# A change to a kernel

A Trainium2 kernel in Tile. Each change is traced through the code before it is run; then its result is given, and at the end why.

## The inputs

From the reference program:

~~~python
D_MODEL = 2048
BATCH = 1
SEQ = 256
DEPTH = 2
HEAD_DIM = 128
ROPE_THETA = 10000.0
Q_BLK = 128
NSA_HEADS = 8
NSA_KV_HEADS = 2
NSA_GROUP = NSA_HEADS // NSA_KV_HEADS
CMP_LEN = 32
CMP_STRIDE = 16
SEL_LEN = 64
SEL_TOPK = 16
WIN = 512
SEL_FORCE = 1.0e4
SB_HEADS = 8
DIFF_HEADS = 8
LAMBDA_STD = 0.1
N_EVEN = (DEPTH + 1) // 2
N_ODD = DEPTH // 2
DEEPNORM_ALPHA = (2.0 * DEPTH) ** 0.25
DEEPNORM_BETA = (8.0 * DEPTH) ** -0.25
LN_EPS = 1e-5
RMS_EPS = 1e-5
A_Q = NSA_HEADS * HEAD_DIM
A_KV = NSA_KV_HEADS * HEAD_DIM
A_GATES = 3 * NSA_HEADS
B_W = SB_HEADS * HEAD_DIM
EVEN_SIZES = (A_Q, A_KV, A_KV, A_KV, A_KV, A_KV, A_KV, A_GATES, A_Q, B_W, B_W, B_W, B_W)
EVEN_IN = A_Q + 6 * A_KV + A_GATES + A_Q + 4 * B_W
EVEN_OUT = A_Q + B_W
C_W = DIFF_HEADS * 2 * HEAD_DIM
ODD_SIZES = (C_W, C_W, C_W, C_W)
ODD_IN = 4 * C_W
ODD_OUT = C_W
kernel_name = 'hybrid_nsa_stickbreak_diffattn_deepnorm'
_drawn_inputs = setup_inputs
def setup_inputs(seed: int = 0) -> dict:
    key = jax.random.key(seed)
    k = jax.random.split(key, 24)
    nrm = lambda kk, shape, sc: jax.random.normal(kk, shape, jnp.float32) * sc
    d = HEAD_DIM
    return {
        'x': nrm(k[0], (BATCH, SEQ, D_MODEL), 1.0),
        'ev_w_in': nrm(k[1], (N_EVEN, D_MODEL, EVEN_IN), D_MODEL ** -0.5),
        'ev_pe_k': nrm(k[2], (N_EVEN, CMP_LEN, d), 0.1),
        'ev_pe_v': nrm(k[3], (N_EVEN, CMP_LEN, d), 0.1),
        'ev_w1_k': nrm(k[4], (N_EVEN, CMP_LEN * d, d), (CMP_LEN * d) ** -0.5),
        'ev_w2_k': nrm(k[5], (N_EVEN, d, d), d ** -0.5),
        'ev_w1_v': nrm(k[6], (N_EVEN, CMP_LEN * d, d), (CMP_LEN * d) ** -0.5),
        'ev_w2_v': nrm(k[7], (N_EVEN, d, d), d ** -0.5),
        'ev_w_out': nrm(k[8], (N_EVEN, EVEN_OUT, D_MODEL), EVEN_OUT ** -0.5 * DEEPNORM_BETA),
        'ev_ln_g': 1.0 + nrm(k[9], (N_EVEN, D_MODEL), 0.02),
        'ev_ln_b': nrm(k[10], (N_EVEN, D_MODEL), 0.02),
        'od_w_in': nrm(k[11], (N_ODD, D_MODEL, ODD_IN), D_MODEL ** -0.5),
        'od_lq1': nrm(k[12], (N_ODD, d), LAMBDA_STD),
        'od_lk1': nrm(k[13], (N_ODD, d), LAMBDA_STD),
        'od_lq2': nrm(k[14], (N_ODD, d), LAMBDA_STD),
        'od_lk2': nrm(k[15], (N_ODD, d), LAMBDA_STD),
        'od_gn_g': 1.0 + nrm(k[16], (N_ODD, DIFF_HEADS * 2 * d), 0.02),
        'od_w_out': nrm(k[17], (N_ODD, ODD_OUT, D_MODEL), ODD_OUT ** -0.5 * DEEPNORM_BETA),
        'od_ln_g': 1.0 + nrm(k[18], (N_ODD, D_MODEL), 0.02),
        'od_ln_b': nrm(k[19], (N_ODD, D_MODEL), 0.02),
    }
def setup_inputs(seed=0):
    import zlib
    import numpy as np
    out = dict(_drawn_inputs(seed))
    spreads = {}
    factors = {'ev_pe_k': 8.0,
     'ev_pe_v': 8.0,
     'ev_w1_k': 7.295,
     'ev_w2_k': 7.713,
     'ev_ln_g': 2.714,
     'od_lq1': 3.571,
     'od_lk1': 3.935,
     'od_lq2': 5.347,
     'od_lk2': 5.36,
     'od_gn_g': 8.0,
     'od_ln_g': 2.843,
     'od_ln_b': 2.913}
    for name, (base, spread) in spreads.items():
        noise = np.random.default_rng([zlib.crc32(name.encode()), seed]).standard_normal(out[name].shape)
        drawn = base * np.exp(spread * noise) if base else spread * noise
        out[name] = __import__('jax').numpy.asarray(drawn.astype(out[name].dtype))
    for name, factor in factors.items():
        out[name] = (out[name] * factor).astype(out[name].dtype)
    return out
~~~

## The kernel

This version passes the check below.

~~~python
import math
from contextlib import ExitStack
import numpy as np
import concourse.bass as bass
import concourse.tile as tile
from concourse import mybir
from concourse._compat import with_exitstack
F32 = mybir.dt.float32
F32R = mybir.dt.float32r
AF = mybir.ActivationFunctionType
ALU = mybir.AluOpType
P = 128
SEQ = 256
DM = 2048
NK = DM // P
HD = 128
NT = SEQ // P
SCALE = HD ** -0.5
BIG = 1.0e30
ALPHA = 4.0 ** 0.25
LN_EPS = 1e-5
RMS_EPS = 1e-5
LAMBDA_INIT = 0.8 - 0.6 * math.exp(-0.3)
NCMP = 15
STACK = 64 + NCMP
N_WARM = 9
LIMIT = 2
_SIZES = (1024, 256, 256, 256, 256, 256, 256, 24, 1024, 1024, 1024, 1024, 1024)
_NAMES = ("qa", "kc", "vc", "ks", "vs", "kw", "vw", "ga", "gate_a", "qb", "kb", "vb", "gate_b")
_OFF = dict(zip(_NAMES, np.cumsum((0,) + _SIZES[:-1]).tolist()))
EV_WS = (["kc", "vc", "ks", "kw"], "qa", "qb", "kb", "gate_a", "gate_b")
EV_XS_W = 390
_CW = (("cosq", 256), ("sinq", 256), ("cosk", 256), ("sink", 256), ("mpos", 256), ("mneg", 256),
       ("mcmp", 30), ("rowv", 2), ("ident", 128))
_CO = {}
_o = 0
for _n, _w in _CW:
    _CO[_n] = (_o, _w)
    _o += _w
NCST = _o
def _constants():
    pos = np.arange(SEQ, dtype=np.float32)
    inv = np.float32(10000.0) ** (-np.arange(0, HD, 2, dtype=np.float32) / np.float32(HD))
    ang = (pos[:, None] * inv[None, :]).astype(np.float32)
    cos = np.cos(ang).T.astype(np.float32)
    sin = np.sin(ang).T.astype(np.float32)
    c = np.zeros((P, NCST), np.float32)
    def put(name, a):
        o, w = _CO[name]
        c[:, o:o + w] = a
    cc = np.concatenate([cos, cos], 0)
    ss = np.concatenate([sin, -sin], 0)
    put("cosq", cc * np.float32(-SCALE))
    put("sinq", ss * np.float32(-SCALE))
    put("cosk", cc)
    put("sink", ss)
    q = np.arange(P)[:, None]
    k = np.arange(P)[None, :]
    z = np.zeros((P, P), np.float32)
    put("mpos", np.concatenate([z, np.where(k > q, BIG, 0.0)], 1))
    put("mneg", np.concatenate([z, np.where(k >= q, -BIG, 0.0)], 1))
    t = np.arange(SEQ).reshape(NT, P).T[:, :, None]
    n = np.arange(NCMP)[None, None, :]
    put("mcmp", np.where(16 * n + 31 > t, BIG, 0.0).reshape(P, 30))
    put("rowv", np.where(t[:, :, 0] >= 31, 1.0, 0.0))
    put("ident", np.eye(P))
    return c
@with_exitstack
def hybrid_trunk(ctx: ExitStack, tc: tile.TileContext, a):
    nc = tc.nc
    PS = bass.MemoryType.PSUM
    cpool = ctx.enter_context(tc.tile_pool(name="cpool", bufs=1))
    wpool = ctx.enter_context(tc.tile_pool(name="wpool", bufs=1))
    upool = ctx.enter_context(tc.tile_pool(name="upool", bufs=1))
    work = ctx.enter_context(tc.tile_pool(name="work", bufs=1))
    small = ctx.enter_context(tc.tile_pool(name="small", bufs=4))
    pp = ctx.enter_context(tc.tile_pool(name="pp", bufs=1, space=PS))
    NU = 28
    NW = 12
    def unit(name, shape, dt=F32):
        return upool.tile([P] + list(shape), dt, tag="unit", bufs=NU, name=name)
    def wk(name, shape, parts=P, dt=F32):
        return work.tile([parts] + list(shape), dt, tag="w", bufs=NW, name=name)
    def acc(name):
        return pp.tile([P, 512], F32, tag="acc", bufs=4, name=name)
    def ps_s(name):
        return pp.tile([P, 512], F32, tag="m", bufs=4, name=name)
    def ps_t(name):
        return pp.tile([P, 512], F32, tag="m", bufs=4, name=name)
    def ps_o(name):
        return pp.tile([P, 512], F32, tag="m", bufs=4, name=name)
    zero = cpool.tile([P, 512], mybir.dt.bfloat16, name="zero")
    nc.vector.memset(zero, 0.0)
    idle = ps_o("idle")
    for _ in range(N_WARM):
        nc.tensor.matmul(idle, zero[:, :P], zero, start=True, stop=True)
    def split(h, l, src):
        nc.scalar.copy(h, src)
        nc.vector.tensor_sub(l, src, h.bitcast(F32))
    def mm3(o, lhs, rhs, start, stop):
        (ah, al), (bh, bl) = lhs, rhs
        nc.tensor.matmul(o, ah, bh, start=start, stop=False, skip_group_check=True)
        nc.tensor.matmul(o, ah, bl, start=False, stop=False, skip_group_check=True)
        nc.tensor.matmul(o, al, bh, start=False, stop=stop, skip_group_check=True)
    def raw_tile(n):
        return wpool.tile([P, 2048], F32, tag="wr", bufs=3, name="wr")[:, :n]
    def part(name, n):
        return wpool.tile([P, 1024], F32R, tag=name, bufs=4, name=name)[:, :n]
    def unit_part(name, n):
        return unit(name, [1024], F32R)[:, :n]
    def load_split(src, n, alloc=part, pieces=None, m=1):
        raw = raw_tile(n)
        if not pieces:
            nc.sync.dma_start(raw, src)
        out = []
        for s in range(2):
            h, l = alloc("wh", n // 2), alloc("wl", n // 2)
            w = n // 2 // m
            for j in range(m):
                d = slice((m * s + j) * w, (m * s + j + 1) * w)
                if pieces:
                    pieces(m * s + j)
                    nc.sync.dma_start(raw[:, d], src[:, d])
                split(h[:, j * w:(j + 1) * w], l[:, j * w:(j + 1) * w], raw[:, d])
            out.append((h, l))
        return out
    staged = []
    def tick():
        for g in staged[:LIMIT]:
            if next(g, g) is g:
                staged.remove(g)
    def drain():
        while staged:
            tick()
    def ws_block(src, ps, xx, low_first):
        parts = load_split(src.rearrange("p k c -> p (k c)"), 2048)
        h, l = ([z.rearrange("p (k c) -> p k c", c=P) for z in zs] for zs in zip(*parts))
        runs = [(h, ps, slice(0, 2 * SEQ)), (l, ps[:, :SEQ], slice(0, SEQ))]
        if low_first:
            runs.reverse()
        for r, (w, o, cs) in enumerate(runs):
            for k in range(NK):
                nc.tensor.matmul(o, w[k // 8][:, k % 8], xx(k)[:, cs], start=(r + k == 0), stop=(r == 1 and k == NK - 1),
                                 skip_group_check=True)
    def ws_pair(src, i, name, xx):
        out = wk("wsum", [2, SEQ])
        for c in range(2):
            ps = acc(f"{name}{c}")
            ws_block(src[i + c], ps, xx, c == 1)
            nc.scalar.copy(out[:, c], ps[:, SEQ:])
            nc.vector.tensor_add(out[:, c], out[:, c], ps[:, :SEQ])
            tick()
        return out
    def xs_parts(src, w, kc, alloc=part, pieces=None, m=1):
        return load_split(src[:, 4 * kc:4 * kc + 4, :].rearrange("p k c -> p (k c)"), 4 * w, alloc, pieces, m)
    def xs_mm(o, t, parts, half, k0, w, xh, xl, start, stop, c0=0):
        h, l = (p.rearrange("p (k c) -> p k c", c=w) for p in parts[half])
        s = slice(t * P, (t + 1) * P)
        cs = slice(c0, c0 + o.shape[1])
        for j in range(2):
            k = k0 + 2 * half + j
            nc.tensor.matmul(o, xh(k)[:, s], h[:, j, cs], start=(start and j == 0), stop=False)
            nc.tensor.matmul(o, xh(k)[:, s], l[:, j, cs], start=False, stop=False)
            nc.tensor.matmul(o, xl(k)[:, s], h[:, j, cs], start=False, stop=(stop and j == 1))
    def xs_group(src, w, name, xh, xl):
        ps = [acc(f"{name}{t}") for t in range(NT)]
        for kc in range(4):
            parts = xs_parts(src, w, kc)
            for t, half in [(t, half) for t in range(NT) for half in range(2)]:
                xs_mm(ps[t][:, :w], t, parts, half, 4 * kc, w, xh, xl, kc + half == 0, kc + half == 4)
            tick()
        return ps
    def xs_apart(src, name, xh, xl, in_units, orders, ready, n_last=1, m=1):
        parts = [None] * 4
        for t in range(NT):
            n = n_last if t == NT - 1 else 1
            for c in range(n):
                w = 512 // n
                ps = acc(f"{name}{t}{c}")
                for i, kc in enumerate(orders[t]):
                    if parts[kc] is None:
                        parts[kc] = xs_parts(src, 512, kc, unit_part if kc in in_units else part, m=m)
                    for half in range(2):
                        xs_mm(ps[:, :w], t, parts[kc], half, 4 * kc, 512, xh, xl, i + half == 0, i + half == 4, c * w)
                    tick()
                ready(t, c * w, ps[:, :w])
    cst = cpool.tile([P, NCST], F32, name="cst")
    sml = cpool.tile([P, 112], F32, name="sml")
    def C(name):
        o, w = _CO[name]
        return cst[:, o:o + w]
    def new_lhs(name):
        return [unit(f"{name}{i}", [2, 2, SEQ], F32R) for i in range(8)]
    def lhs_of(parts):
        return [lambda k, j=j: parts[k // 2][:, k % 2, j, :] for j in range(2)]
    def both_of(parts):
        return lambda k: parts[k // 2][:, k % 2].rearrange("p j t -> p (j t)")
    def two(parts, j, i):
        return parts[i][:, :, j, :]
    xT = new_lhs("xT")
    xh, xl = lhs_of(xT)
    xx = both_of(xT)
    xraw = [unit("xraw", [4, SEQ]) for _ in range(4)]
    def load_x(i, k, n):
        nc.sync.dma_start(xraw[i][:, k:k + n], a["xT"][:, 4 * i + k:4 * i + k + n, :])
    def split_x(i, k, n):
        xr = xraw[i][:, k:k + n]
        m = min(n, 2)
        for j in range(0, n, m):
            u, b = divmod(4 * i + k + j, 2)
            split(two(xT, 0, u)[:, b:b + m], two(xT, 1, u)[:, b:b + m], xr[:, j:j + m])
    def first_groups(srcs, w):
        ps = [[acc(f"ev0_{t}") for t in range(NT)], [ps_o(f"ev1_{t}") for t in range(NT)]]
        for kc in range(4):
            n = 1 if kc == 0 else 2
            raws = [raw_tile(4 * w) for _ in srcs]
            for k0 in range(0, 4, n):
                load_x(kc, k0, n)
                if k0 % 2 == 0:
                    hl = [(part("wh", 2 * w), part("wl", 2 * w)) for _ in srcs]
                for g, src in enumerate(srcs):
                    begin = kc + k0 + g == 0
                    (nc.scalar if begin else nc.sync).dma_start(
                        raws[g][:, k0 * w:(k0 + n) * w],
                        src[:, 4 * kc + k0:4 * kc + k0 + n, :].rearrange("p k c -> p (k c)"))
                    if begin:
                        nc.scalar.preload_act_table_set("natural_log_exp_and_others")
                split_x(kc, k0, n)
                for g in range(len(srcs)):
                    h, l = (z[:, (k0 % 2) * w:(k0 % 2 + n) * w] for z in hl[g])
                    split(h, l, raws[g][:, k0 * w:(k0 + n) * w])
                    for t in range(NT):
                        s = slice(t * P, (t + 1) * P)
                        for j in range(n):
                            k = 4 * kc + k0 + j
                            o, cs = ps[g][t][:, :w], slice(j * w, (j + 1) * w)
                            nc.tensor.matmul(o, xh(k)[:, s], h[:, cs], start=(k == 0), stop=False)
                            nc.tensor.matmul(o, xh(k)[:, s], l[:, cs], start=False, stop=False)
                            nc.tensor.matmul(o, xl(k)[:, s], h[:, cs], start=False, stop=(k == NK - 1))
        return ps
    first = first_groups([a["ev_xs"][0], a["ev_xs"][1]], EV_XS_W)
    ident = C("ident")
    rst1 = cpool.tile([P, 2, 256], F32, name="rst1")
    rst0 = cpool.tile([P, 2, 128], F32, name="rst0")
    for r in (rst1, rst0):
        nc.gpsimd.memset(r, 1.0)
        nc.gpsimd.memset(r[:, :, r.shape[2] - 1:], 0.0)
    rst = (rst0, rst1)
    nlam = cpool.tile([P, 1], F32, name="nlam")
    gn1 = cpool.tile([P, NK], F32, name="gn1")
    def load_constants():
        nc.sync.dma_start(cst, a["cst"])
        nc.sync.dma_start(sml, a["sml"])
        lqk = wk("lqk", [4, HD])
        nc.sync.dma_start(lqk, bass.AP(tensor=a["lqk"].tensor, offset=a["lqk"].offset, ap=[[0, P], [HD, 4], [1, HD]]))
        lsum = cpool.tile([P, 4], F32, name="lsum")
        ljunk = wk("ljunk", [HD])
        for i in range(2):
            nc.vector.scalar_tensor_tensor(ljunk, lqk[:, 2 * i], 1.0, lqk[:, 2 * i + 1], op0=ALU.mult, op1=ALU.mult,
                                           accum_out=lsum[:, i:i + 1])
        nc.scalar.activation(lsum[:, 2:4], lsum[:, 0:2], AF.Exp)
        nc.vector.scalar_tensor_tensor(nlam, lsum[:, 3:4], LAMBDA_INIT, lsum[:, 2:3], op0=ALU.subtract, op1=ALU.subtract)
        nc.vector.tensor_scalar(gn1, sml[:, 64:80], 1.0 - LAMBDA_INIT, None, op0=ALU.mult)
    def rope(ps, cos, sin, out):
        t1 = wk("rope1", [2, SEQ])
        t2 = wk("rope2", [2, SEQ])
        bc = lambda x: x[:, None, :].to_broadcast([x.shape[0], 2, SEQ])
        nc.vector.tensor_mul(t1, ps, bc(cos))
        nc.vector.tensor_mul(t2[0:64], ps[64:128], bc(sin[64:128]))
        nc.vector.tensor_mul(t2[64:128], ps[0:64], bc(sin[0:64]))
        nc.vector.tensor_add(out, t1, t2)
    def log_sigmoid_parts(g, w, tag):
        e = wk(tag, [512])[:, :w]
        nc.scalar.activation(e, g, AF.Abs)
        nc.scalar.activation(e, e, AF.Exp, scale=-1.0)
        nc.scalar.activation(e, e, AF.Ln, bias=1.0)
        return e
    def sigmoid_from(g, w):
        e = log_sigmoid_parts(g, w, "sg_e")
        nc.vector.scalar_tensor_tensor(e, g, 0.0, e, op0=ALU.min, op1=ALU.subtract)
        nc.scalar.activation(e, e, AF.Exp)
        return e
    def silu(g, w):
        e = sigmoid_from(g, w)
        s = wk("silu", [512])[:, :w]
        nc.vector.tensor_mul(s, e, g)
        return s
    def rsqrt(out, v, n, name):
        y = small.tile([P, n], F32, name=name + "y")
        u = small.tile([P, n], F32, name=name + "u")
        nc.scalar.activation(y, v, AF.Ln)
        nc.scalar.activation(y, y, AF.Exp, scale=-0.5)
        nc.vector.tensor_mul(u, y, y)
        nc.vector.tensor_mul(u, u, v)
        nc.vector.tensor_scalar(u, u, -0.5, 1.5, op0=ALU.mult, op1=ALU.add)
        nc.vector.tensor_mul(out, u, y)
    def softmax_rows(ps, n, mask, name):
        sm = wk(name, [2, 256])
        st = small.tile([P, 6], F32, name=name + "st")
        for c in range(2):
            nc.vector.tensor_tensor_reduce(out=sm[:, c, :n], in0=ps[:, c, :], in1=mask[:, 256 - n:], op0=ALU.add,
                                           op1=ALU.min, scale=1.0, scalar=3.0e38, accum_out=st[:, c:c + 1])
        for c in range(2):
            nc.scalar.activation(sm[:, c, :n], sm[:, c, :n], AF.Exp, scale=-1.0, bias=st[:, c:c + 1],
                                 accum_out=st[:, 2 + c:3 + c])
        nc.vector.reciprocal(st[:, 4:6], st[:, 2:4])
        return sm, st[:, 4:6]
    def transposed(p, t, ps):
        for k in range(t + 1):
            o = (t + k) * P
            nc.tensor.transpose(ps[:, o:o + P], p[:, k * P:(k + 1) * P], ident)
    def add_pv(o, v, pT, start, stop):
        nc.tensor.matmul(o, v(0), pT[:, 0:256], start=start, stop=False, skip_group_check=True)
        nc.tensor.matmul(o[:, P:], v(1), pT[:, 256:384], start=False, stop=stop, skip_group_check=True)
    ws, xs = a["ev_ws"], a["ev_xs"]
    vsw = [unit(f"vsw{i}", [NT, 512], F32R) for i in range(2)]
    vb = [unit(f"vb{i}", [NT, 512]) for i in range(2)]
    gat = cpool.tile([P, NT, 24], F32, name="gat")
    for g in range(4):
        if g == 2:
            load_constants()
        ps = first[g] if g < 2 else xs_group(xs[g], EV_XS_W, f"ev{g}_", xh, xl)
        for t in range(NT):
            if g == 0:
                s = sigmoid_from(ps[t][:, :24], 24)
                nc.vector.tensor_copy(gat[:, t], s)
            c0 = 24 if g == 0 else 0
            while c0 < EV_XS_W:
                d = EV_XS_W * g + c0 - 24
                n = min(EV_XS_W - c0, 512 - d % 512)
                dst = slice(d % 512, d % 512 + n)
                if d < 512:
                    split(vsw[0][:, t, dst], vsw[1][:, t, dst], ps[t][:, c0:c0 + n])
                else:
                    nc.scalar.copy(vb[d // 512 - 1][:, t, dst], ps[t][:, c0:c0 + n])
                c0 += n
    gv = gat.rearrange("p t (h b) -> p t h b", b=3)
    gcmp = cpool.tile([P, NT, 8], F32, name="gcmp")
    nc.vector.tensor_mul(gcmp, gv[:, :, :, 0], C("rowv")[:, :, None].to_broadcast([P, NT, 8]))
    kvT = unit("kvT", [2, 2, SEQ])
    for i in range(2):
        ps = ws_pair(ws, 2 * i, f"kc{i}", xx)
        nc.scalar.copy(kvT[:, i], ps)
    kr = [unit(f"kr{i}", [2, 2, SEQ], F32R) for i in range(2)]
    for i in range(2):
        ps = ws_pair(ws, 4 + 2 * i, f"kr{i}", xx)
        k = wk("kr", [2, SEQ])
        rope(ps, C("cosk"), C("sink"), k)
        split(kr[0][:, :, i, :], kr[1][:, :, i, :], k)
    kcmpT = cpool.tile([P, 2, NCMP], F32, name="kcmpT")
    vcmp = cpool.tile([STACK, 2, HD], F32R, name="vcmp")
    pcTs = unit("pcT", [2, 2 * SEQ], F32R)
    pcT = [pcTs[:STACK, j] for j in range(2)]
    for z in (vcmp.rearrange("p h n -> p (h n)"), *pcT):
        nc.vector.tensor_copy(z, zero[:STACK, :z.shape[1]])
    made = set()
    def compress(i):
        blk = unit("blk", [32, 30])
        base = kvT[:, i, 0, 0:1]
        src = bass.AP(tensor=base.tensor, offset=base.offset,
                      ap=[list(base.ap[0]), [1, 32], [SEQ, 2], [16, NCMP]])
        pe = sml[:, 32 * i:32 * i + 32]
        nc.vector.tensor_add(blk.rearrange("p l (h n) -> p l h n", h=2), src,
                             pe[:, :, None, None].to_broadcast([P, 32, 2, NCMP]))
        w1s = []
        def load_w1(c):
            w1s.append([unit("w1", [8, HD]) for _ in range(2)])
            for j in range(2):
                nc.sync.dma_start(w1s[c][j], a["w1"][i, :, 16 * c + 8 * j:16 * c + 8 * j + 8, :])
        yield
        load_w1(0)
        yield
        load_w1(1)
        ps = ps_s("cmp1")
        for c, w1 in enumerate(w1s):
            for l2 in range(16):
                l = 16 * c + l2
                j = l % 4
                nc.tensor.matmul(ps[32 * j:32 * j + 30, :HD], blk[:, l, :], w1[l2 // 8][:, l2 % 8, :],
                                 start=(l < 4), stop=(l >= 28), skip_group_check=True)
        hs = wk("cmph", [HD])
        h4 = wk("cmph4", [4, HD], 30)
        for j in range(4):
            nc.vector.tensor_copy(h4[:, j], ps[32 * j:32 * j + 30, :HD])
        nc.vector.tensor_add(h4[:, 0:2], h4[:, 0:2], h4[:, 2:4])
        nc.vector.tensor_add(h4[:, 0], h4[:, 0], h4[:, 1])
        e = h4[:, 2]
        nc.scalar.activation(e, h4[:, 0], AF.Abs)
        nc.scalar.activation(e, e, AF.Exp, scale=-1.0)
        nc.scalar.activation(e, e, AF.Ln, bias=1.0)
        nc.vector.scalar_tensor_tensor(e, h4[:, 0], 0.0, e, op0=ALU.min, op1=ALU.subtract)
        nc.scalar.activation(e, e, AF.Exp)
        nc.vector.tensor_mul(hs[:30], h4[:, 0], e)
        for _ in range(2):
            yield
        pt = ps_t("cmpt")
        nc.tensor.transpose(pt[:, :30], hs[:30], ident[:30, :30])
        hT = wk("cmphT", [30])
        nc.vector.tensor_copy(hT, pt[:, :30])
        w2 = wk("w2", [HD])
        nc.sync.dma_start(w2, a["w2"][i])
        yield
        ps2 = ps_s("cmp2")
        if i == 0:
            nc.tensor.matmul(ps2[:, :30], w2, hT, start=True, stop=True)
            nc.vector.tensor_copy(kcmpT.rearrange("p h n -> p (h n)"), ps2[:, :30])
        else:
            for h in range(2):
                nc.tensor.matmul(ps2[:NCMP, h * HD:(h + 1) * HD], hT[:, h * NCMP:(h + 1) * NCMP], w2,
                                 start=True, stop=True)
            v = vcmp.rearrange("p h n -> p (h n)")
            split(v[0:NCMP], v[64:64 + NCMP], ps2[:NCMP, :256])
            nc.scalar.copy(v[32:32 + NCMP], ps2[:NCMP, :256])
        made.add(i)
    oT = new_lhs("oT")
    hold = {}
    def held(i):
        if i // 2 not in hold:
            hold[i // 2] = unit("hold", [4, SEQ])
        return hold[i // 2][:, 2 * (i % 2):2 * (i % 2) + 2]
    def nsa_proj(i):
        ps = ws_pair(ws, 8 + 2 * i, f"qa{i}", xx)
        qc = wk("qc", [2, SEQ])
        nc.scalar.activation(qc, ps, AF.Copy, scale=-SCALE)
        qr = wk("qr", [2, SEQ])
        rope(ps, C("cosq"), C("sinq"), qr)
        qs = unit("qs", [2, 2, SEQ], F32R)
        split(qs[:, 0], qs[:, 1], qr)
        return qc, qs
    def nsa_attn(i, qc, qs):
        while 0 not in made:
            yield
        kv = i // 2
        sc = ps_s("sc")
        scv = sc[:, :60].rearrange("p (h t n) -> p h t n", h=2, t=NT)
        for h in range(2):
            for t in range(NT):
                nc.tensor.matmul(scv[:, h, t, :], qc[:, h, t * P:(t + 1) * P], kcmpT[:, kv, :], start=True, stop=True)
        pc = small.tile([P, 4, NCMP], F32, name="pc", bufs=2)
        stc = small.tile([P, 12], F32, name="stc")
        m2 = C("mcmp")[:, None, :].to_broadcast([P, 2, 30])
        nc.vector.tensor_add(pc.rearrange("p (h t) n -> p h (t n)", h=2), sc[:, :60].rearrange("p (h x) -> p h x", h=2), m2)
        bc4 = lambda x: x[:, :, None].to_broadcast([P, 4, NCMP])
        nc.vector.tensor_reduce(stc[:, 0:4], pc, op=ALU.min, axis=mybir.AxisListType.X)
        nc.vector.tensor_sub(pc, pc, bc4(stc[:, 0:4]))
        nc.scalar.activation(pc, pc, AF.Exp, scale=-1.0)
        nc.vector.tensor_reduce(stc[:, 4:8], pc, op=ALU.add, axis=mybir.AxisListType.X)
        nc.vector.reciprocal(stc[:, 8:12], stc[:, 4:8])
        nc.vector.tensor_mul(stc[:, 8:12].rearrange("p (h t) -> p h t", h=2),
                             stc[:, 8:12].rearrange("p (h t) -> p h t", h=2),
                             gcmp[:, :, 2 * i:2 * i + 2].rearrange("p t h -> p h t"))
        nc.vector.tensor_mul(pc, pc, bc4(stc[:, 8:12]))
        def scores(h):
            hh = 2 * i + h
            out = []
            for t in range(NT):
                n = (t + 1) * P
                s = ps_s("ss")[:, :2 * n].rearrange("p (b n) -> p b n", b=2)
                mm3(s, [qs[:, j, h, t * P:(t + 1) * P] for j in range(2)], [z[:, kv, :, :n] for z in kr], True, True)
                p, r = softmax_rows(s, n, C("mpos"), "sm")
                nc.vector.tensor_mul(r, r, gv[:, t, hh, 1:3])
                for b in range(2):
                    nc.vector.tensor_scalar(p[:, b, :n], p[:, b, :n], r[:, b:b + 1], None, op0=ALU.mult)
                out.append(p)
            return out
        def turned(h, p):
            p0, p1 = ps_t("pT0").rearrange("p (b q) -> p b q", b=2), ps_t("pT1")[:, :256].rearrange("p (b q) -> p b q", b=2)
            for b in range(2):
                nc.tensor.transpose(p0[:, b, :P], p[0][:, b, :P], ident)
                nc.tensor.transpose(p0[:, b, P:], p[1][:, b, :P], ident)
                nc.tensor.transpose(p1[:, b], p[1][:, b, P:], ident)
            split(pk0[0][:, :, h], pk0[1][:, :, h], p0)
            split(pk1[0][:, :, h], pk1[1][:, :, h], p1)
        p0 = scores(0)
        yield
        yield
        tc_ = ps_t("tcmp")
        for x in range(4):
            nc.tensor.transpose(tc_[:NCMP, x * P:(x + 1) * P], pc[:, x, :], ident)
        pT = pcT[i % 2]
        split(pT[0:NCMP], pT[32:32 + NCMP], tc_[:NCMP, :])
        nc.scalar.copy(pT[64:64 + NCMP], tc_[:NCMP, :])
        pk0 = [unit(f"pk0{j}", [2, 2, SEQ], F32R) for j in range(2)]
        pk1 = [wk(f"pk1{j}", [2, 2, P], P, F32R) for j in range(2)]
        turned(0, p0)
        p1 = scores(1)
        yield
        yield
        turned(1, p1)
        yield
        while 1 not in made:
            yield
        po = ps_o("po")
        late = po.rearrange("p (h t) -> p h t", h=2)[:, :, P:]
        v = lambda k, b: [z[:, k, b * 256 + kv * HD:b * 256 + (kv + 1) * HD] for z in vsw]
        for b in range(2):
            mm3(po, v(0, b), [z[:, b].rearrange("p h q -> p (h q)") for z in pk0], b == 0, False)
            mm3(late, v(1, b), [z[:, b] for z in pk1], False, False)
        nc.tensor.matmul(po, vcmp[:, kv], pT, start=False, stop=True, skip_group_check=True)
        po = po.rearrange("p (h t) -> p h t", h=2)
        nc.scalar.copy(held(i), po)
    def sb_proj(i):
        ps = ws_pair(ws, 16 + 2 * i, f"qb{i}", xx)
        qb = wk("qc", [2, SEQ])
        nc.scalar.activation(qb, ps, AF.Copy, scale=SCALE)
        ps = ws_pair(ws, 24 + 2 * i, f"kb{i}", xx)
        kb = wk("qr", [2, SEQ])
        nc.scalar.copy(kb, ps)
        ks = unit("ks", [2, 2, SEQ], F32R)
        split(ks[:, 0], ks[:, 1], kb)
        q1 = wk("q1", [2, 2, P], P, F32R)
        split(q1[:, 0], q1[:, 1], qb[:, :, P:])
        return qb, kb, q1, ks
    def sb_attn(i, qb, kb, q1, ks):
        a = []
        for t in range(NT):
            n = (t + 1) * P
            zp = ps_s("sz")[:, :2 * n]
            for h in range(2):
                o = zp[:, h * n:(h + 1) * n]
                if t == 0:
                    nc.tensor.matmul(o, qb[:, h, :P], kb[:, h, :P], start=True, stop=True)
                else:
                    mm3(o, [q1[:, j, h] for j in range(2)], [ks[:, j, h] for j in range(2)], True, True)
            z = wk("sbz", [512])[:, :2 * n]
            z3 = z.rearrange("p (h n) -> p h n", h=2)
            nc.vector.tensor_add(z3, zp.rearrange("p (h n) -> p h n", h=2),
                                 C("mneg")[:, None, 256 - n:].to_broadcast([P, 2, n]))
            e = log_sigmoid_parts(z, 2 * n, "sbe")
            nc.vector.scalar_tensor_tensor(e, z, 0.0, e, op0=ALU.max, op1=ALU.add)
            cum = wk("sbc", [512])[:, :2 * n]
            nc.vector.tensor_tensor_scan(cum[:, ::-1], rst[t].rearrange("p h n -> p (h n)")[:, ::-1], e[:, ::-1], 0.0,
                                         op0=ALU.mult, op1=ALU.add)
            nc.vector.tensor_sub(z, z, cum)
            nc.scalar.activation(z, z, AF.Exp)
            a.append(z3)
        yield
        yield
        aT = []
        for h in range(2):
            pT = ps_t(f"pTb{h}")
            for t in range(NT):
                transposed(a[t][:, h], t, pT)
            pTs = wk(f"pTs{h}", [384])
            nc.scalar.copy(pTs, pT[:, :384])
            aT.append(pTs)
        yield
        po = ps_o("po").rearrange("p (h t) -> p h t", h=2)
        for h in range(2):
            hh = 2 * i + h
            v = lambda k: vb[hh // 4][:, k, hh % 4 * HD:(hh % 4 + 1) * HD]
            add_pv(po[:, h, :], v, aT[h], True, True)
        nc.scalar.copy(held(4 + i), po)
    def gate_pair(i):
        ps = ws_pair(ws, 32 + 2 * i, f"gate{i}", xx)
        s = silu(ps.rearrange("p c t -> p (c t)"), 512)
        nc.vector.tensor_mul(s, s, held(i).rearrange("p c t -> p (c t)"))
        split(two(oT, 0, i), two(oT, 1, i), s.rearrange("p (c t) -> p c t", c=2))
    steps = [(nsa_proj, nsa_attn, i) for i in range(4)] + [(sb_proj, sb_attn, i) for i in range(4)]
    for n, (proj, attn, i) in enumerate(steps):
        now = proj(i)
        if n < 2:
            staged.append(compress(n))
        if n == 0:
            first = now
        elif n == 1:
            staged.append(attn(0, *first))
            staged.append(attn(1, *now))
        else:
            staged.append(attn(i, *now))
    for i in range(8):
        gate_pair(i)
    def cols(halves, c):
        return halves[c // 2][:, c % 2 * 512:(c % 2 + 1) * 512]
    def load_gb(g_src, b_src):
        gb = []
        for src in (g_src, b_src):
            us = [unit("lngb", [1024]) for _ in range(2)]
            for j in range(2):
                nc.sync.dma_start(us[j], src[j * 1024:(j + 1) * 1024].partition_broadcast(P))
            gb.append(us)
        return gb
    def out_layer(wout, lhs, resid, name, finish, g=None, n_last=1):
        oh, ol = lhs_of(lhs)
        stats = [small.tile([P, 8, 6], F32, name=f"bn{t}", bufs=2) for t in range(NT)]
        count = [0] * NT
        def ready(c, t, c0, ps):
            n = ps.shape[1]
            r = cols(resid[t], c)[:, c0:c0 + n]
            nc.vector.scalar_tensor_tensor(r, r, ALPHA, ps, op0=ALU.mult, op1=ALU.add)
            nc.vector.bn_stats(stats[t][:, count[t]], r)
            count[t] += 1
            end = c == 3 and c0 + n == 512
            if end:
                mv = small.tile([P, 8], F32, name="mv")
                nc.vector.bn_aggr(mv[:, 0:2], stats[t][:, :count[t]])
                mean, var, y, ve, u, rstd, nmr = (mv[:, j:j + 1] for j in range(7))
                nc.scalar.activation(y, var, AF.Ln, bias=eps)
                nc.vector.tensor_scalar(ve, var, LN_EPS, None, op0=ALU.add)
                nc.scalar.activation(y, y, AF.Exp, scale=-0.5)
                nc.vector.scalar_tensor_tensor(u, y, ve, y, op0=ALU.mult, op1=ALU.mult)
                nc.vector.scalar_tensor_tensor(nmr, mean, -1.0, y, op0=ALU.mult, op1=ALU.mult)
                nc.vector.tensor_scalar(u, u, -0.5, 1.5, op0=ALU.mult, op1=ALU.add)
                nc.vector.tensor_mul(nmr, nmr, u)
                nc.vector.tensor_mul(rstd, u, y)
            if g is not None:
                nc.vector.tensor_mul(r, r, cols(g, c)[:, c0:c0 + n])
            if end:
                f = finish(t, rstd, nmr)
                next(f)
                staged.append(f)
        for c in range(3):
            ps = xs_group(wout[c], 512, f"{name}{c}_", oh, ol)
            for t in range(NT):
                ready(c, t, 0, ps[t])
        xs_apart(wout[3], f"{name}3_", oh, ol, (0, 1), ((0, 1, 2, 3), (2, 3, 0, 1)),
                 lambda t, c0, ps: ready(3, t, c0, ps), n_last)
    eps = cpool.tile([P, 1], F32, name="eps")
    nc.vector.memset(eps, LN_EPS)
    resid = []
    for t in range(NT):
        x = [unit(f"x{t}", [1024]) for _ in range(2)]
        for j in range(2):
            nc.sync.dma_start(x[j], a["x"][t * P:(t + 1) * P, j * 1024:(j + 1) * 1024])
        resid.append(x)
    yT = new_lhs("yT")
    def normalise(t, scale, bias):
        for c in range(4):
            r = cols(resid[t], c)
            nc.scalar.activation(r, r, AF.Identity, scale=scale, bias=bias)
        yield
        ts = slice(t * P, (t + 1) * P)
        for c in range(4):
            pt = ps_t("yt")
            y = wk("yt", [4, P])
            for k in range(4):
                nc.tensor.transpose(pt[:, k * P:(k + 1) * P], cols(resid[t], c)[:, k * P:(k + 1) * P], ident)
            for k in range(4):
                j = 4 * c + k
                nc.vector.tensor_scalar(y[:, k], pt[:, k * P:(k + 1) * P], sml[:, 80 + j:81 + j], sml[:, 96 + j:97 + j],
                                        op0=ALU.mult, op1=ALU.add)
            for j in range(2):
                split(two(yT, 0, 2 * c + j)[:, :, ts], two(yT, 1, 2 * c + j)[:, :, ts], y[:, 2 * j:2 * j + 2])
            yield
    out_layer(a["ev_wo"], oT, resid, "eo", normalise)
    yh, yl = lhs_of(yT)
    yy = both_of(yT)
    ws, xs = a["od_ws"], a["od_xs"]
    v1 = [[unit(f"v1_{g}", [NT, 512], F32R) for _ in range(2)] for g in range(4)]
    xs_apart(xs[0], "odv0_", yh, yl, (2, 3), ((0, 1, 2, 3),) * 2, lambda t, c0, ps: split(*[z[:, t] for z in v1[0]], ps), m=2)
    def scale_resid(g, b):
        for c in range(4):
            for t in range(NT):
                r = cols(resid[t], c)
                nc.vector.tensor_mul(r, r, cols(g, c))
                nc.vector.tensor_add(r, r, cols(b, c))
                yield
    staged.append(scale_resid(*load_gb(a["ev_g"], a["ev_b"])))
    for g in range(1, 4):
        ps = xs_group(xs[g], 512, f"odv{g}_", yh, yl)
        for t in range(NT):
            split(*[z[:, t] for z in v1[g]], ps[t])
    o1 = []
    rms = cpool.tile([P, 8, NT], F32, name="rms")
    def diff_proj(h):
        ps = ws_pair(ws, 4 * h, f"q{h}", yy)
        q = wk("qr", [2, SEQ])
        rope(ps, C("cosq"), C("sinq"), q)
        ps = ws_pair(ws, 4 * h + 2, f"k{h}", yy)
        k = wk("qc", [2, SEQ])
        rope(ps, C("cosk"), C("sink"), k)
        ks = unit("ks", [2, 2, SEQ], F32R)
        split(ks[:, 0], ks[:, 1], k)
        q1 = wk("q1", [2, 2, P], P, F32R)
        split(q1[:, 0], q1[:, 1], q[:, :, P:])
        return q, k, q1, ks
    def diff_attn(h, q, k, q1, ks):
        yield
        ps_ = []
        for t in range(NT):
            n = (t + 1) * P
            s = ps_s("sd")[:, :2 * n].rearrange("p (b n) -> p b n", b=2)
            for c in range(2):
                if t == 0:
                    nc.tensor.matmul(s[:, c], q[:, c, :P], k[:, c, :P], start=True, stop=True)
                else:
                    mm3(s[:, c], [q1[:, j, c] for j in range(2)], [ks[:, j, c] for j in range(2)], True, True)
            p, r = softmax_rows(s, n, C("mpos"), "sm")
            nc.vector.tensor_mul(r[:, 1:2], r[:, 1:2], nlam)
            nc.scalar.activation(p[:, 1, :n], p[:, 1, :n], AF.Copy, scale=r[:, 1:2])
            nc.vector.scalar_tensor_tensor(p[:, 0, :n], p[:, 0, :n], r[:, 0:1], p[:, 1, :n], op0=ALU.mult, op1=ALU.add)
            ps_.append(p[:, 0])
        yield
        yield
        aT = ps_t("aT")
        for t in range(NT):
            transposed(ps_[t], t, aT)
        aTs = [wk(f"aTs{j}", [384], P, F32R) for j in range(2)]
        split(*aTs, aT[:, :384])
        yield
        po = ps_o("po").rearrange("p (t e) -> p t e", t=NT)
        vv = lambda kt: [z[:, kt, (h % 2) * 256:(h % 2) * 256 + 256] for z in v1[h // 2]]
        aa = lambda j: [z[:, j * P:(j + 1) * P] for z in aTs]
        mm3(po[:, 0], aa(0), vv(0), True, True)
        mm3(po[:, 1], aa(1), vv(0), True, False)
        mm3(po[:, 1], aa(2), vv(1), False, True)
        if h % 2 == 0:
            o1.append(unit("o1", [NT, 512]))
        o = o1[-1][:, :, (h % 2) * 256:(h % 2) * 256 + 256]
        nc.vector.tensor_copy(o, po)
        ss = small.tile([P, NT], F32, name="ss")
        for t in range(NT):
            sq = wk("sq", [256])
            nc.scalar.activation(sq, po[:, t], AF.Square, accum_out=ss[:, t:t + 1])
        nc.vector.tensor_scalar(ss, ss, 1.0 / 256.0, RMS_EPS, op0=ALU.mult, op1=ALU.add)
        rsqrt(rms[:, h], ss, NT, "rms")
    for h in range(8):
        staged.append(diff_attn(h, *diff_proj(h)))
    oT = new_lhs("oT1")
    def gate_group(g):
        ps = xs_group(xs[4 + g], 512, f"odg{g}_", yh, yl)
        sg = []
        for t in range(NT):
            s = silu(ps[t], 512)
            for j in range(2):
                sl = slice(j * 256, j * 256 + 256)
                nc.vector.scalar_tensor_tensor(s[:, sl], o1[g][:, t, sl], rms[:, 2 * g + j, t:t + 1], s[:, sl],
                                               op0=ALU.mult, op1=ALU.mult)
            sg.append(s)
        return sg
    def gate_out(g, sg):
        yield
        for j in range(2):
            pt = ps_t("ot").rearrange("p (b t) -> p b t", b=2)
            for b in range(2):
                for t in range(NT):
                    c = 2 * j + b
                    nc.tensor.transpose(pt[:, b, t * P:(t + 1) * P], sg[t][:, c * P:(c + 1) * P], ident)
            for b in range(2):
                c = 2 * j + b
                gs = gn1[:, 4 * g + c:4 * g + c + 1]
                h, l = (two(oT, z, 2 * g + j)[:, b] for z in range(2))
                nc.scalar.activation(h, pt[:, b], AF.Copy, scale=gs)
                nc.vector.scalar_tensor_tensor(l, pt[:, b], gs, h.bitcast(F32),
                                               op0=ALU.mult, op1=ALU.subtract)
    for g in range(4):
        staged.append(gate_out(g, gate_group(g)))
    drain()
    g, b = load_gb(a["od_g"], a["od_b"])
    def store(t, scale, bias):
        last = t == NT - 1
        us = [None] * 4
        if last:
            us = [None, ps_s("u1"), ps_s("u2"), ps_t("u3")]
            diag = wk("diag", [P])
            for c in range(1, 4):
                nc.tensor.matmul(us[c], ident, cols(b, c), start=True, stop=False)
            nc.vector.tensor_scalar(diag, ident, bias, None, op0=ALU.mult)
            for c in range(1, 4):
                nc.tensor.matmul(us[c], diag, cols(g, c), start=False, stop=True)
        yield
        for c in range(4):
            r = cols(resid[t], c)
            u = us[c]
            if u is None:
                u = wk("u", [512])
                nc.vector.scalar_tensor_tensor(u, cols(g, c), bias, cols(b, c), op0=ALU.mult, op1=ALU.add)
            n = 256 if last and c in (0, 3) else 512
            for j in range(0, 512, n):
                nc.vector.scalar_tensor_tensor(r[:, j:j + n], r[:, j:j + n], scale, u[:, j:j + n],
                                               op0=ALU.mult, op1=ALU.add)
                nc.sync.dma_start(a["out"][t * P:(t + 1) * P, c * 512 + j:c * 512 + j + n], r[:, j:j + n])
            yield
    out_layer(a["od_wo"], oT, resid, "oo", store, g, 2)
    drain()
def _layout(x, ev_w_in, ev_pe_k, ev_pe_v, ev_w1_k, ev_w2_k, ev_w1_v, ev_w2_v, ev_w_out, ev_ln_g, ev_ln_b,
            od_w_in, od_lq1, od_lk1, od_lq2, od_lk2, od_gn_g, od_w_out, od_ln_g, od_ln_b):
    f = lambda z: np.ascontiguousarray(np.asarray(z))
    def grouped(w, width):
        n = w.shape[1] // width
        return f(w.reshape(NK, P, n, width).transpose(2, 1, 0, 3))
    x = np.asarray(x)[0]
    w = np.asarray(ev_w_in)[0]
    col = lambda n: w[:, _OFF[n]:_OFF[n] + _SIZES[_NAMES.index(n)]]
    ws_cols = [col(n) for n in ("kc", "vc", "ks", "kw", "qa", "qb", "kb", "gate_a", "gate_b")]
    xs_cols = [col(n) for n in ("ga", "vs", "vw", "vb")]
    wo = np.asarray(od_w_in)[0]
    q, k, v, g = (wo[:, i * DM:(i + 1) * DM] for i in range(4))
    qk = np.concatenate([q.reshape(DM, 8, 256), k.reshape(DM, 8, 256)], axis=2).reshape(DM, 2 * DM)
    return {
        "x": f(x),
        "xT": f(x.T.reshape(NK, P, SEQ).transpose(1, 0, 2)),
        "cst": _constants(),
        "sml": f(np.concatenate([np.asarray(ev_pe_k)[0].T, np.asarray(ev_pe_v)[0].T,
                                 np.asarray(od_gn_g)[0].reshape(NK, P).T,
                                 np.asarray(ev_ln_g)[0].reshape(NK, P).T,
                                 np.asarray(ev_ln_b)[0].reshape(NK, P).T], axis=1)),
        "lqk": f(np.concatenate([np.asarray(z) for z in (od_lq1, od_lk1, od_lq2, od_lk2)], axis=0)),
        "ev_ws": grouped(np.concatenate(ws_cols, axis=1), P),
        "ev_xs": grouped(np.concatenate(xs_cols, axis=1), EV_XS_W),
        "w1": f(np.stack([np.asarray(z)[0].reshape(32, P, HD).transpose(1, 0, 2) for z in (ev_w1_k, ev_w1_v)])),
        "w2": f(np.stack([np.asarray(z)[0] for z in (ev_w2_k, ev_w2_v)])),
        "ev_wo": grouped(np.asarray(ev_w_out)[0], 512),
        "ev_g": f(np.asarray(ev_ln_g)[0]),
        "ev_b": f(np.asarray(ev_ln_b)[0]),
        "od_ws": grouped(qk, P),
        "od_xs": grouped(np.concatenate([v, g], axis=1), 512),
        "od_wo": grouped(np.asarray(od_w_out)[0], 512),
        "od_g": f(np.asarray(od_ln_g)[0]),
        "od_b": f(np.asarray(od_ln_b)[0]),
    }
def build(arrays):
    import concourse.bacc as bacc
    nc = bacc.Bacc("TRN2", target_bir_lowering=False, num_devices=1)
    aps = {n: nc.dram_tensor(f"in_{n}_dram", v.shape, mybir.dt.from_np(v.dtype), kind="ExternalInput").ap()
           for n, v in arrays.items()}
    aps["out"] = nc.dram_tensor("out_0_dram", (SEQ, DM), F32, kind="ExternalOutput").ap()
    with tile.TileContext(nc) as tc:
        hybrid_trunk(tc, aps)
    return nc
def kernel(**inputs):
    from concourse.bass_utils import run_bass_kernel_spmd as run
    arrays = _layout(**inputs)
    nc = build(arrays)
    r = run(nc, [{f"in_{n}_dram": v for n, v in arrays.items()}], core_ids=[0])
    return r.results[0]["out_0_dram"].reshape(1, SEQ, DM)
~~~

## The check

Each version is built for the chip and then run in the instruction-level simulator with its race detector on. The run must end, and the outputs must be finite and agree with the reference within bounds. A version can fail by a data race, a semaphore race, a deadlock, NaN or inf, wrong values, a read of memory that it has not written, or a refusal by the build. The simulator fills memory that was never written with NaN and refuses most reads of bytes that still belong to an earlier tile. Tile gives a tile its slot at its first write; tiles of one tag take their slots in the order in which the code first writes them, while other ready work may be reordered; a deadlock over slots is found when the kernel is built.

## Change 1, to the kernel above

~~~diff
--- before.py
+++ after.py
@@ -75,12 +75,15 @@
     work = ctx.enter_context(tc.tile_pool(name="work", bufs=1))
     small = ctx.enter_context(tc.tile_pool(name="small", bufs=4))
     pp = ctx.enter_context(tc.tile_pool(name="pp", bufs=1, space=PS))
-    NU = 28
-    NW = 12
+    NU = 27
+    NW = 10
+    NPT = 3
     def unit(name, shape, dt=F32):
         return upool.tile([P] + list(shape), dt, tag="unit", bufs=NU, name=name)
     def wk(name, shape, parts=P, dt=F32):
         return work.tile([parts] + list(shape), dt, tag="w", bufs=NW, name=name)
+    def ptile(name):
+        return work.tile([P, 2, 3 * P], F32, tag="pt", bufs=NPT, name=name)
     def acc(name):
         return pp.tile([P, 512], F32, tag="acc", bufs=4, name=name)
     def ps_s(name):
@@ -305,6 +308,11 @@
                                  accum_out=st[:, 2 + c:3 + c])
         nc.vector.reciprocal(st[:, 4:6], st[:, 2:4])
         return sm, st[:, 4:6]
+    def turned(src, dst, part):
+        for i in (2 * part, 2 * part + 1):
+            for j in range(4):
+                a, b = slice(32 * i, 32 * i + 32), slice(32 * j, 32 * j + 32)
+                nc.scalar.copy(dst[b, :, a], src[a, :, b])
     def transposed(p, t, ps):
         for k in range(t + 1):
             o = (t + k) * P
@@ -452,7 +460,7 @@
         nc.vector.tensor_mul(pc, pc, bc4(stc[:, 8:12]))
         def scores(h):
             hh = 2 * i + h
-            out = []
+            out = ptile("p")
             for t in range(NT):
                 n = (t + 1) * P
                 s = ps_s("ss")[:, :2 * n].rearrange("p (b n) -> p b n", b=2)
@@ -460,19 +468,23 @@
                 p, r = softmax_rows(s, n, C("mpos"), "sm")
                 nc.vector.tensor_mul(r, r, gv[:, t, hh, 1:3])
                 for b in range(2):
-                    nc.vector.tensor_scalar(p[:, b, :n], p[:, b, :n], r[:, b:b + 1], None, op0=ALU.mult)
-                out.append(p)
+                    nc.vector.tensor_scalar(out[:, b, t * P:t * P + n], p[:, b, :n], r[:, b:b + 1], None, op0=ALU.mult)
+            flat = out.rearrange("p b x -> p (b x)")
+            nc.vector.transpose(flat, flat)
             return out
-        def turned(h, p):
-            p0, p1 = ps_t("pT0").rearrange("p (b q) -> p b q", b=2), ps_t("pT1")[:, :256].rearrange("p (b q) -> p b q", b=2)
-            for b in range(2):
-                nc.tensor.transpose(p0[:, b, :P], p[0][:, b, :P], ident)
-                nc.tensor.transpose(p0[:, b, P:], p[1][:, b, :P], ident)
-                nc.tensor.transpose(p1[:, b], p[1][:, b, P:], ident)
-            split(pk0[0][:, :, h], pk0[1][:, :, h], p0)
-            split(pk1[0][:, :, h], pk1[1][:, :, h], p1)
+        def turn(p):
+            q = ptile("pT")
+            for part in range(2):
+                turned(p.rearrange("p b (s c) -> p (b s) c", c=P), q.rearrange("p b (s c) -> p (b s) c", c=P), part)
+                yield
+            yield q
+        def parts_of(h, q):
+            split(pk0[0][:, :, h], pk0[1][:, :, h], q[:, :, :SEQ])
+            split(pk1[0][:, :, h], pk1[1][:, :, h], q[:, :, SEQ:])
         p0 = scores(0)
         yield
+        t0 = turn(p0)
+        next(t0)
         yield
         tc_ = ps_t("tcmp")
         for x in range(4):
@@ -482,11 +494,16 @@
         nc.scalar.copy(pT[64:64 + NCMP], tc_[:NCMP, :])
         pk0 = [unit(f"pk0{j}", [2, 2, SEQ], F32R) for j in range(2)]
         pk1 = [wk(f"pk1{j}", [2, 2, P], P, F32R) for j in range(2)]
-        turned(0, p0)
+        next(t0)
         p1 = scores(1)
         yield
-        yield
-        turned(1, p1)
+        parts_of(0, next(t0))
+        t1 = turn(p1)
+        next(t1)
+        yield
+        next(t1)
+        yield
+        parts_of(1, next(t1))
         yield
         while 1 not in made:
             yield
~~~

### Trace

1. The diff, in order.
 - `NU` 28 to 27 (4096 B slots), `NW` 12 to 10 (2048 B slots), new tag "pt" with 3 slots of 2·384·4 = 3072 B.
 - New outer `turned`: ScalarE copies of 32×32 blocks, SBUF to SBUF.
 - `scores` writes scaled rows into one `ptile` and runs `nc.vector.transpose(flat, flat)`.
 - Inner PE `turned` and its "m" tiles pT0/pT1 are removed. `turn` (a generator) and `parts_of` come in.
 - `nsa_attn` has new yields. `pk1` is now first written after `scores(1)`.

2. Space. The change is −4096 −4096 +9216 = +1024 B.
 - "wr" 24576, wh+wl 32768, unit 110592, w 20480, pt 9216: 197632.
 - cpool, padded to 32 B: 1024+6784+448+1024+2048+32+64+32+192+64+128+1024+32+64 = 12960.
 - small: 128+128+128+512+256+768+128+128 = 2176.
 - The sum is 212768. The Trainium skill's SBUF page gives about 208 KiB usable, 212992. It just fits.

3. Is the block transpose right? The skill's VectorE page says that the DVE transposes 32×32 blocks independently, and that its destination is SBUF. `turned` then writes `dst[b, :, a]` from `src[a, :, b]`, for i = 0,1 in part 0 and i = 2,3 in part 1, with j = 0..3. All 16 blocks are written before `parts_of` reads. Columns 0:128 hold t=0, 128:256 hold t=1 k=0, and 256:384 hold t=1 k=1. So `q[:, :, :SEQ]` is the old p0 and `q[:, :, SEQ:]` the old p1. All 384 columns of `out` are written (0:128, then 128:384). Values are right.

4. Does `next` deliver the tile? First call: part 0. Second: part 1. Third: `yield q`. Both t0 and t1 get three calls. Closed.

5. Segments of `nsa_attn` (N): s1 scores(0); s2 part 0; s3 tcmp, part 1, scores(1); s4 parts_of(0), q1 part 0; s5 part 1; s6 parts_of(1); s7 po. That is seven nexts. The old code took six.

6. Ticks. Each `ws_pair` gives two, and `staged[:2]` advances. `nsa_proj(1)` gives T1-2, (2) T3-4, (3) T5-6; `sb_proj(0)` T7-10, (1) T11-14, (2) T15-18, (3) T19-22. compress takes six nexts: c0 over T1-6, c1 over T3-8. Then N0 T7-13, N1 T9-15, N2 T14-20, N3 T16-22. `sb_attn(0)` (B0) has s1 at T21, s2 at T22, s3 at T23. B1 s1 comes at T23, after B0 s3 in that tick.

7. Can "pt" lock with 3 slots? At T10 N0 holds p1 and q1, N1 holds p0, and N1's q is a fourth. N0's part 1 copies read p1 and write q1, both already in slots. They depend on nothing of N1's q, so they can be moved ahead and p1 is released. Closed: crowded, not cyclic.

8. Tag "w" with 10 slots. Each `sb_proj` leaves three tiles (`qb`, `kb`, `q1`) until its own `sb_attn` s1. After `sb_proj(2)`, nine belong to B0, B1, B2. N2's two `pk1` must go first for `q1` of B2. Their reader is N2's po (T20), which needs an "m" slot beside N3's two `ss` tiles, and that is free, so it can run ahead. Closed.

9. In `sb_proj(3)`: first pair's `wsum` is the tenth. Next in order are N3's two `pk1` (T19). `wsum` is freed only by `qb` of B3, later in order. B0's three can be freed: its two sz tiles are PSUM tag "m", come after N2's po, and their matmuls need no "w" tile. So B0's three go and both `pk1` enter. Then `qb3` enters, and the first `wsum` goes.

10. Second pair: `nc.scalar.copy(out[:, c], ...)` first-writes a second `wsum` before T21. N3's `pk1` leave through its po (T22), which needs a third "m" slot beside the two sz tiles, and that is free. Remaining holders: B1 three, B2 three, `qb3`, `wsum`: 8.

11. B0 s1, t = 0. `z = wk("sbz")` takes slot 9 and `e` slot 10. `cum = wk("sbc")` is first written by `tensor_tensor_scan` and needs an eleventh. Which holder can go?
 - `e` is read by that scan itself.
 - `z` is read by `tensor_sub(z, z, cum)` and then by the transposes.
 - `wsum` is read by the copy into `kb3`, a "w" tile ordered after `cum`.
 - `qb3` is read by the split into `q1` of B3, also after it, and by B3's attention.
 - B1's and B2's three are read by their sz matmuls. Those sz tiles are "m" tiles first written after B0's `pTb0`, whose first write is a transpose of `a[0]`, which needs `cum`.
 Every holder waits on `cum`, and `cum` waits on a holder. The cycle is complete.

12. Would the old size have held at this point? 8 + z,e,cum = 11; then e and cum of t=0 go, and z0,z1,e1,cum1 give 12. Twelve slots suffice exactly, so the count agrees with the old constant, and ten do not. Reordering offers no exit, since the blocking edges are data edges and the slot orders of "w" and "m".

13. Remaining places. The ScalarE copies move between 32-aligned partition starts with 32 partitions each, all in SBUF, and source and destination are different tiles. `pk0` is written by `parts_of` before po reads it.

14. Weighing: the rewritten transpose gives the right layout and the space just fits. The shortage of "w" slots at B0's first `sbc` holds on every schedule and should be found while the kernel is built. The forecast is a deadlock over slots.

Verdict before the run: it deadlocks (chance of passing: 5 in 100).

### Result

The version deadlocked.

~~~text
DeadlockException: Deadlock detected!
Tile sbc_2994 (needed by I-2995, InstTensorScalarPtr from kernel.py::549) is waiting for a slot of tag 'w' of pool 'work' (bufs=10); all of that tag's slots are held by q1_2406, q1_2797, qc_2235, qc_2619, qc_2932, qr_2401, qr_2792, sbe_2989, sbz_2987, wsum_2934.
Tile gate20_3390 (needed by I-3401, InstMatmult from kernel.py::146) is waiting for a slot of tag 'acc' of pool 'pp' (bufs=4); all of that tag's slots are held by gate00_3085, gate01_3174, gate10_3238, gate11_3327.
Tile wh_3546 (needed by I-3548, InstTensorCopy from kernel.py::101) is waiting for a slot of tag 'wh' (without tag= or offset=, a tile's tag is its name) of pool 'wpool' (bufs=4); all of that tag's slots are held by wh_3393, wh_3397, wh_3482, wh_3486.
Tile wr_3709 (needed by I-3710, InstDMACopy from kernel.py::117) is waiting for a slot of tag 'wr' (without tag= or offset=, a tile's tag is its name) of pool 'wpool' (bufs=3); all of that tag's slots are held by wr_3544, wr_3601, wr_3664.
If the tiles on a line above must be live at the same time, raise bufs= for their tag or give some of them another tag.
  line 841, in kernel: nc = build(arrays)
  line 835, in build: with tile.TileContext(nc) as tc:
~~~

## Trying a fix

Step 11 names this fault: sbc_2994 is the eleventh "w" tile against bufs=10. The holders are B1's and B2's three each, qc_2932, wsum_2934, sbz_2987 and sbe_2989. A repair has to take `z` out of "w"; both `z` pieces need 256 + 512 = 768 columns, exactly one `ptile`.

~~~diff
--- before.py
+++ after.py
@@ -531,4 +531,5 @@
     def sb_attn(i, qb, kb, q1, ks):
         a = []
+        zs = ptile("sbz").rearrange("p b x -> p (b x)")
         for t in range(NT):
             n = (t + 1) * P
@@ -540,5 +541,5 @@
                 else:
                     mm3(o, [q1[:, j, h] for j in range(2)], [ks[:, j, h] for j in range(2)], True, True)
-            z = wk("sbz", [512])[:, :2 * n]
+            z = zs[:, 2 * t * P:2 * t * P + 2 * n]
             z3 = z.rearrange("p (h n) -> p h n", h=2)
             nc.vector.tensor_add(z3, zp.rearrange("p (h n) -> p h n", h=2),
~~~

At B0's first scan "w" holds eight tiles plus `e` and `cum`: exactly ten. For t = 1 the first `e` and `cum` are gone. At T23 B1's sz matmuls and B0's po free enough slots. "pt" is free of the four `nsa_attn` runs' tiles by then, and bytes do not change. The remaining risk is a miscount at the exact bound, or wrong values from the new transpose, which this deadlock hid. Chance of passing: 77 in 100.

The patched version stopped with an error in the simulator.

~~~text
RuntimeError: this transposing instruction writes a block's results over that block's input or a later one's, which is refused. Write the output to bytes that the input does not cover.
~~~

### A second try, on top of the first

The run shows that the slot fault is gone: the version now builds and runs, and a second fault that it hid shows. The simulator refuses `nc.vector.transpose(flat, flat)` in `scores`, a line of change 1: input and output are the same 768 columns, so each block's result lands on its own input. Step 3 checked the layout and not the overlap. It is the only `nc.vector.transpose` printed. The repair can give the output other bytes without a third "pt" tile per half. So `scores` transposes into a new `ptile`, and the block copies of `turn` write back into `out`, whose rows are dead after the transpose. The pair of tiles replaces the old p and q; each half still uses two "pt" tiles.

~~~diff
--- before.py
+++ after.py
@@ -470,9 +470,9 @@
                 for b in range(2):
                     nc.vector.tensor_scalar(out[:, b, t * P:t * P + n], p[:, b, :n], r[:, b:b + 1], None, op0=ALU.mult)
-            flat = out.rearrange("p b x -> p (b x)")
-            nc.vector.transpose(flat, flat)
-            return out
-        def turn(p):
-            q = ptile("pT")
+            blocks = ptile("pB")
+            nc.vector.transpose(blocks.rearrange("p b x -> p (b x)"), out.rearrange("p b x -> p (b x)"))
+            return blocks, out
+        def turn(pair):
+            p, q = pair
             for part in range(2):
                 turned(p.rearrange("p b (s c) -> p (b s) c", c=P), q.rearrange("p b (s c) -> p (b s) c", c=P), part)
~~~

Input and output no longer overlap, and all 16 blocks of each square are copied back before `parts_of` reads. With three "pt" slots, at T9 N0 holds its first `out` and its second pair. The second `pB` goes by copies that need no slot, and `parts_of(0)` frees the first `out`, so N1's pair enters. Bytes stay as they were. The main risk is the new order of slots meeting the ten of "w", then a wrong value. Chance of passing: 80 in 100.

The patched version passed the check.

The run confirms both repairs together: the scheduler found slots, no transpose was refused, and the outputs agreed; it was not run on a chip. The patch cures both faults and keeps the change. Its cost is in "pt" slots: each half holds two of them from its transpose on, and `sbz` now waits for one too. The first try's "has to take `z` out" was too strong: the fault asks for fewer "w" tiles alive at that point or more slots for the tag, and another holder could have been moved instead. Storing `z` in a `unit` tile was another place, not tried.

## Why change 1 failed

A tile that has its slot keeps it until its last access, read or write, has finished, and a tag's tiles take slots in the order of their first writes. Ten holders that each wait on the eleventh tile therefore never end. The message gives the first half, Tile's order the second. Before the change, `NW = 12` left room for the `sbz` tiles in "w".

The second fault has its own rule, stated by the simulator's error for this instruction: an `nc.vector.transpose` in SBUF may not write a block's results over that block's input or a later one's. Before the change the turning was done by `nc.tensor.transpose` from "w" tiles into PSUM tiles, so input and output never shared bytes.

On a chip. The build stops while the instructions are being ordered, so no program exists and nothing reaches a chip.

The trace in hindsight. Steps 9 to 11 decided the forecast: their ten holders and their blocked tile match the first message one for one.

Step 12 draws too much from "the count agrees with the old constant". Its 12 belongs to the changed schedule. In the passing kernel B0 starts at tick 19, with B1's three, B2's three and one `wsum`: 7, so z0, z1, e1 and cum1 make 11, once N3's `pk1` pair has left through its `po`.

Step 3 followed the layout only. Its "Values are right" passed over the fact that `nc.vector.transpose(flat, flat)` reads and writes the same bytes, which the simulator refused once the slots sufficed. With that line mended, the patched version passed with the layout of step 3, the tags and sizes of step 2 and the ScalarE copies of step 13.

To carry over. When a change lowers a tag's `bufs`, adds a tile to the tag or adds a `yield` to a staged generator, recount the tick at which each later generator starts, and list the live tiles of the tag at that point against the slots, including those of projections already issued. When it adds a transposing instruction, check also that no block's result lands on that block's input or a later block's; an output in bytes that the input does not cover is always clear of this.
